# A change to a kernel

A Trainium2 kernel in Tile for eight cores. Each change is traced through the code before it is run; then its result is given, and at the end why.

## The inputs

From the reference program:

~~~python
D_MODEL = 1024
BATCH = 1
SEQ = 512
DEPTH = 1
HEAD_DIM = 64
A_HEADS = 8
A_KV_HEADS = 2
B_HEADS = 8
B_KV_HEADS = 2
WINDOW = 128
BLOCK = 128
GRID_W = 64
ROPE_THETA = 10000.0
N_EXPERTS = 32
TOP_K = 4
D_FF = 1024
MOE_BLOCK = 128
SWIGLU_LIMIT = 7.0
SWIGLU_ALPHA = 1.702
LN_EPS = 1e-5
RMS_EPS = 1e-6
NEG_INF = -1e30
DN_ALPHA = (2.0 * DEPTH) ** 0.25
DN_BETA = (8.0 * DEPTH) ** -0.25
A_Q = A_HEADS * HEAD_DIM
A_KV = A_KV_HEADS * HEAD_DIM
B_Q = B_HEADS * HEAD_DIM
B_KV = B_KV_HEADS * HEAD_DIM
IN_SPLITS = (A_Q, A_KV, A_KV, B_Q, B_KV, B_KV, D_MODEL, D_MODEL)
IN_WIDTH = sum(IN_SPLITS)
IN_OFFSETS = tuple(int(o) for o in np.cumsum(IN_SPLITS)[:-1])
ALIBI_SLOPES = tuple(2.0 ** (-8.0 * (h + 1) / A_HEADS) for h in range(A_HEADS))
kernel_name = "hybrid_window_grid_attn_moe_deepnorm"
~~~

The reference program's inputs, by name, type and shape, before any split over the cores:

~~~text
x: bfloat16 [1, 512, 1024]
ln0_g: bfloat16 [1024]
ln0_b: bfloat16 [1024]
w_in: bfloat16 [1, 1024, 3584]
a_sink: bfloat16 [1, 8]
b_q_norm: bfloat16 [1, 64]
b_k_norm: bfloat16 [1, 64]
w_branch_a: bfloat16 [1, 512, 1024]
w_branch_b: bfloat16 [1, 512, 1024]
w_out: bfloat16 [1, 1024, 1024]
ln1_g: bfloat16 [1, 1024]
ln1_b: bfloat16 [1, 1024]
w_router: bfloat16 [1, 1024, 32]
b_router: bfloat16 [1, 32]
w_gate: bfloat16 [1, 32, 1024, 1024]
b_gate: bfloat16 [1, 32, 1024]
w_up: bfloat16 [1, 32, 1024, 1024]
b_up: bfloat16 [1, 32, 1024]
w_down: bfloat16 [1, 32, 1024, 1024]
b_down: bfloat16 [1, 32, 1024]
ln2_g: bfloat16 [1, 1024]
ln2_b: bfloat16 [1, 1024]
~~~

## The kernel

This version passes the check below.

~~~python
import numpy as np
import concourse.bass as bass
from concourse import mybir
F32 = mybir.dt.float32
BF = mybir.dt.bfloat16
ALU = mybir.AluOpType
ACTF = mybir.ActivationFunctionType
AX = mybir.AxisListType
CORES = ("core_a", "core_b", "hbm")
GROUP = [list(range(8))]
ALPHA = 2.0 ** 0.25
NEG = -1e30
CAP = 128
def input_shard_spec():
    e = (None, CORES, None, None)
    b = (None, CORES, None)
    return {"w_gate": e, "w_up": e, "w_down": e, "b_gate": b, "b_up": b}
def _tables():
    tok = np.arange(512)
    row, col = tok // 64, tok % 64
    inv = 10000.0 ** (-np.arange(16, dtype=np.float64) * (2.0 / 32))
    ang_r = (row[:, None] * inv[None, :]).reshape(4, 128, 16).transpose(1, 0, 2).reshape(128, 64)
    ang_c = (col[:, None] * inv[None, :])[:128]
    ang = np.concatenate([ang_r, ang_c], 1)
    halfm = np.zeros((128, 128))
    p = np.arange(128)
    halfm[p[:, None] % 64 == p[None, :] % 64] = 1.0 / 1024
    ident = np.eye(128)
    f32 = np.concatenate([np.cos(ang), np.sin(ang), halfm, ident], 1).astype(np.float32)
    tri = (p[:, None] < p[None, :]).astype(np.float64)
    ones = np.ones((128, 128))
    iota = np.tile(p[None, :], (128, 1)).astype(np.float64)
    selr = np.zeros((128, 128))
    selr[4:6] = 1.0
    selt = np.zeros((128, 4, 64))
    for t in range(4):
        selt[p, t, t * 16 + p % 16] = 1.0
    bf = np.concatenate([ident, selr, ones, tri, iota, selt.reshape(128, 256)], 1).astype(np.float32)
    k = np.arange(384)[None, :]
    dist = np.abs(p[:, None] + 128 - k)
    bias = np.stack([np.where(dist <= 128, -(2.0 ** -(h + 1)) * dist, NEG) for h in range(8)], 1)
    bias = bias.astype(np.float32).reshape(128, 8 * 384)
    return f32, bf, bias
def build(tc, ins, outs, dbg=None):
    nc = tc.nc
    out = outs[0]
    f32t, bft, biast = _tables()
    f32_d = nc.inline_tensor(f32t, name="tab_f32")
    import ml_dtypes
    bf_d = nc.inline_tensor(bft.astype(ml_dtypes.bfloat16), name="tab_bf")
    bias_d = nc.inline_tensor(biast.astype(ml_dtypes.bfloat16), name="tab_bias")
    x = ins["x"][0]
    w_in = ins["w_in"][0].rearrange("(k p) n -> p k n", p=128)
    from contextlib import ExitStack
    es = ExitStack()
    cst = es.enter_context(tc.tile_pool(name="cst", bufs=1))
    wpool = es.enter_context(tc.tile_pool(name="wp", bufs=13))
    es_p = ExitStack()
    ps = [es_p.enter_context(tc.tile_pool(name="psA", bufs=1, space=bass.MemoryType.PSUM))]
    nbufs = {"bank": 5, "sm": 2, "o": 1}
    def bank(shape, dt=F32, name="bank", tag="bank"):
        return ps[0].tile(shape, dt, name=name, tag=tag, bufs=nbufs[tag])
    def small(shape, dt=F32, name="small"):
        return bank(shape, dt, name, "sm")
    def unit(name):
        return [wpool.tile([128, 4, 1024], BF, name=f"{name}{i}", tag="unit") for i in range(2)]
    def dump(nm, ap):
        if dbg is not None and nm in dbg:
            nc.sync.dma_start(out=dbg[nm], in_=ap)
    pid = nc.sync.partition_id()
    kv = pid // 4
    es_1 = ExitStack()
    es_a = ExitStack()
    pa1 = es_1.enter_context(tc.tile_pool(name="pa1", bufs=1))
    pa = es_a.enter_context(tc.tile_pool(name="pa", bufs=1))
    xt = pa1.tile([128, 4, 1024], BF, name="xt")
    wi = pa1.tile([128, 8, 640], BF, name="wi")
    x_nat = x.rearrange("(t p) d -> p t d", p=128)
    def wslice(dst0, off, n):
        nc.sync.dma_start(out=wi[:, :, dst0:dst0 + n], in_=w_in[:, :, bass.ds(off, n)])
    tf = cst.tile([128, f32t.shape[1]], F32, name="tf")
    tb = cst.tile([128, bft.shape[1]], BF, name="tb")
    gbr = pa1.tile([16, 128], BF, name="gbr")
    gbr1 = pa1.tile([16, 128], BF, name="gbr1")
    grow = pa1.tile([1, 192], BF, name="grow")
    as_row = lambda v: v.rearrange("(o d) -> o d", o=1)
    vecs = [as_row(ins["ln0_g"]), as_row(ins["ln0_b"]), ins["ln1_g"], ins["ln1_b"], ins["ln2_g"], ins["ln2_b"]]
    nc.scalar.dma_start(out=tb[:, 0:384], in_=bf_d[:, 0:384])
    nc.gpsimd.dma_start(out=gbr[0:8, :], in_=ins["ln0_g"].rearrange("(k p) -> k p", p=128))
    nc.gpsimd.dma_start(out=gbr[8:16, :], in_=ins["ln0_b"].rearrange("(k p) -> k p", p=128))
    for t in range(4):
        (nc.sync if t % 2 else nc.scalar).dma_start(out=xt[:, t, :], in_=x_nat[:, t, :])
    wslice(0, 768 + pid * 64, 64)
    wslice(64, 1280 + kv * 64, 64)
    wslice(128, 640 + kv * 64, 64)
    wslice(192, 1408 + kv * 64, 64)
    wslice(256, pid * 64, 64)
    wslice(320, 512 + kv * 64, 64)
    wslice(384, 1536 + pid * 256, 256)
    nc.gpsimd.dma_start(out=grow[:, 0:64], in_=ins["b_q_norm"][0:1, :])
    nc.gpsimd.dma_start(out=grow[:, 64:128], in_=ins["b_k_norm"][0:1, :])
    nc.sync.dma_start(out=tf[:, 0:160], in_=f32_d[:, 0:160])
    nc.sync.dma_start(out=grow[:, 128:129], in_=ins["a_sink"][0:1, bass.ds(pid, 1)])
    biasA = cst.tile([128, 384], BF, name="biasA")
    nc.sync.dma_start(out=biasA[:], in_=bias_d[:, bass.ds(pid * 384, 384)])
    xo = cst.tile([128, 512], BF, name="xo")
    wr = cst.tile([128, 8, 32], BF, name="wr")
    brow = cst.tile([1, 32], BF, name="brow")
    bdn = cst.tile([32, 1024], BF, name="bdn")
    bgr = cst.tile([64, 128], BF, name="bgr")
    brows = cst.tile([128, 1024], BF, name="brows")
    nc.gpsimd.memset(brows[:], 0.0)
    nc.gpsimd.memset(brows[32:33, :], 1.0)
    vrow = cst.tile([8, 512], BF, name="vrow")
    vb = [cst.tile([128, 512], BF, name=nm_) for nm_ in ("g0b", "b0b", "g1b", "b1b", "g2b", "b2b")]
    g0b, b0b, g1b, b1b, g2b, b2b = vb
    smalls = [(gbr1[0:8, :], ins["ln1_g"].rearrange("o (k p) -> (o k) p", p=128)),
              (gbr1[8:16, :], ins["ln1_b"].rearrange("o (k p) -> (o k) p", p=128)),
              (wr[:], ins["w_router"][0].rearrange("(k p) e -> p k e", p=128)),
              (tf[:, 160:416], f32_d[:, 160:416])]
    for h in range(2):
        smalls.append((xo[h * 64:(h + 1) * 64, :], x[bass.ds(pid * 64, 64), h * 512:(h + 1) * 512]))
    for n_ in range(2):
        for h in range(2):
            smalls.append((vb[n_][h * 64:(h + 1) * 64, :], vecs[n_][:, h * 512:(h + 1) * 512].broadcast_to([64, 512])))
    smalls.append((brow[:], ins["b_router"][:, :]))
    for n_ in range(4):
        smalls.append((vrow[2 * n_:2 * n_ + 2, :], vecs[n_ + 2].rearrange("o (h f) -> (o h) f", h=2)))
    smalls.append((tb[:, 384:896], bf_d[:, 384:896]))
    for i, nm in enumerate(("b_gate", "b_up")):
        smalls.append((bgr[i * 32:(i + 1) * 32, :], ins[nm][0].rearrange("e (f p) -> (e f) p", p=128)))
    smalls.append((brows[0:4, :], ins["b_up"][0]))
    smalls.append((bdn[:], ins["b_down"][0]))
    chain = []
    def stream(dst, src):
        d = nc.sync.dma_start(out=dst, in_=src)
        n_ = len(chain)
        depth = 8 if n_ < 18 else 3 if 27 <= n_ < 32 or 40 <= n_ < 46 else 4 if n_ < 76 else 6
        if len(chain) >= depth:
            tc.add_manual_dep(d.ins, chain[-depth].ins.name,
                              mybir.DependencyInfo(mybir.DependencyClass.Sync, mybir.DependencyReason.DATA),
                              reason="bounded backlog")
        chain.append(d)
        for _ in range(min(len(smalls), 1 + len(chain) % 2)):
            dst_, src_ = smalls.pop(0)
            nc.sync.dma_start(out=dst_, in_=src_)
    def stream_mat(dst, m):
        v = m.rearrange("(k p) n -> p k n", p=128)
        for k in range(8):
            stream(dst[k // 4][:, k % 4, :], v[:, k, :])
    wb = unit("wb")
    for h, nm in ((0, "w_branch_a"), (1, "w_branch_b")):
        v = ins[nm][0].rearrange("(s p) n -> p s n", p=64)
        for q in range(4):
            stream(wb[q // 2][h * 64:(h + 1) * 64, 2 * (q % 2):2 * (q % 2) + 2, :], v[:, 2 * q:2 * q + 2, :])
    wo = unit("wo")
    stream_mat(wo, ins["w_out"][0])
    ident, selr, ones, tri, iota = [tb[:, i * 128:(i + 1) * 128] for i in range(5)]
    selt = tb[:, 640:896].rearrange("p (t m) -> p t m", t=4)
    trig = [tf[:, i * 80:(i + 1) * 80] for i in range(2)]
    halfm = tf[:, 160:288]
    identf = tf[:, 288:416]
    mhalf = cst.tile([128, 8], F32, name="mhalf")
    nc.vector.memset(mhalf[:], -0.5)
    def rsqrt(o, v, n):
        nc.gpsimd.tensor_tensor(out=o, in0=v, in1=mhalf[:, 0:n], op=ALU.pow)
    xT = pa.tile([128, 8, 512], BF, name="xT")
    st6 = pa1.tile([128, 4, 2, 6], F32, name="st6")
    mv = pa1.tile([128, 4, 2], F32, name="mv")
    gcf = cst.tile([128, 4, 8], F32, name="gcf")
    gb4 = cst.tile([128, 8, 4], BF, name="gb4")
    nat = pa.tile([128, 4, 6, 64], BF, name="nat")
    kA = pa.tile([128, 512], BF, name="kA")
    nc.gpsimd.memset(nat[:, :, 5, :], 0.0)
    nc.gpsimd.memset(kA[64:128, :], 0.0)
    warm = cst.tile([1, 8], F32, name="warm")
    nc.scalar.activation(warm[:], mhalf[0:1, :], ACTF.Exp)
    gqs = small([128, 128], name="gqs")
    for t in range(4):
        tp = bank([128, 8, 128], BF, name="tp")
        for k in range(8):
            nc.tensor.transpose(tp[:, k, :], xt[:, t, k * 128:(k + 1) * 128], ident)
        nc.scalar.copy(out=xT[:, :, t * 128:(t + 1) * 128], in_=tp[:])
        for h in range(2):
            nc.vector.bn_stats(out=st6[:, t, h, :], in_=xt[:, t, h * 512:(h + 1) * 512])
    gps = small([128, 4, 8], BF, name="gps")
    gpv = gps[:].rearrange("p a k -> p (a k)")
    nc.tensor.transpose(gpv[:, 0:16], gbr[:], ident[0:16, 0:16])
    nc.vector.tensor_copy(out=gcf[:, 0:2], in_=gps[:, 0:2])
    for a in range(2):
        nc.vector.tensor_copy(out=gb4[:, :, 2 * a:2 * a + 2], in_=gps[:, a, :].unsqueeze(2).broadcast_to([128, 8, 2]))
    nc.tensor.matmul(gqs[:], lhsT=ones[0:1, :], rhs=grow[:, 0:128], start=True, stop=True)
    gqk = cst.tile([128, 2, 64], F32, name="gqk")
    nc.scalar.copy(out=gqk[:].rearrange("p a d -> p (a d)"), in_=gqs[:])
    for t in range(4):
        nc.vector.bn_aggr(out=mv[:, t, :], in_=st6[:, t, :, :])
    rstd = pa.tile([128, 4], F32, name="rstd")
    vep = pa1.tile([128, 4], F32, name="vep")
    sv = pa1.tile([128, 4, 3], F32, name="sv")
    nc.vector.tensor_scalar(out=vep[:], in0=mv[:, :, 1], scalar1=1e-5, scalar2=None, op0=ALU.add)
    nc.vector.tensor_scalar(out=sv[:, :, 0], in0=mv[:, :, 0], scalar1=-1.0, scalar2=None, op0=ALU.mult)
    wp_ = pa.tile([128, 8, 640], BF, name="wpr")
    wl = pa.tile([128, 8, 128], BF, name="wl")
    rsqrt(rstd[:], vep[:], 4)
    for k in range(8):
        nc.vector.tensor_scalar(out=wp_[:, k, 0:256], in0=wi[:, k, 0:256], scalar1=gcf[:, 0, k:k + 1], scalar2=None, op0=ALU.mult)
    nc.vector.tensor_mul(out=sv[:, :, 1], in0=vep[:], in1=rstd[:])
    nc.vector.tensor_copy(out=sv[:, :, 2], in_=rstd[:])
    st6r = pa1.tile([128, 4, 3, 2], BF, name="st6r")
    nc.vector.tensor_copy(out=st6r[:, :, :, 0], in_=sv[:])
    nc.vector.tensor_sub(out=st6r[:, :, :, 1], in0=sv[:], in1=st6r[:, :, :, 0])
    for k in range(8):
        nc.vector.scalar_tensor_tensor(out=wl[:, k, :], in0=wi[:, k, 0:128], scalar=gcf[:, 0, k:k + 1], in1=wp_[:, k, 0:128], op0=ALU.mult, op1=ALU.subtract)
    shi = pa.tile([4, 640], BF, name="shi")
    slo = pa.tile([4, 640], BF, name="slo")
    def fold_act(c0, c1):
        for k in range(8):
            nc.scalar.activation(wp_[:, k, c0:c1], wi[:, k, c0:c1], ACTF.Copy, scale=gcf[:, 0, k:k + 1])
    def colsum(c0, c1):
        sA = small([4, 512], name="sA")
        n = c1 - c0
        for k in range(8):
            nc.tensor.matmul(sA[:, 0:n], lhsT=gb4[:, k, :], rhs=wi[:, k, c0:c1], start=(k == 0), stop=(k == 7))
        nc.scalar.copy(out=shi[:, c0:c1], in_=sA[:, 0:n])
        nc.vector.tensor_sub(out=slo[:, c0:c1], in0=sA[:, 0:n], in1=shi[:, c0:c1])
    colsum(0, 256)
    fold_act(256, 384)
    pns = [bank([128, 2, 256], name=f"pn{i}") for i in range(2)]
    for k in range(8):
        for t in range(4):
            nc.tensor.matmul(pns[t // 2][:, t % 2, :], lhsT=xT[:, k, t * 128:(t + 1) * 128], rhs=wp_[:, k, 0:256], start=(k == 0 and t % 2 == 0), stop=False)
    rp = small([6, 512], BF, name="rp")
    for t in range(4):
        tc.keep_in_program_order(nc.tensor.transpose(rp[:, t * 128:(t + 1) * 128], st6r[:, t].rearrange("p a b -> p (a b)"), ident))
    rows = pa.tile([6, 512], BF, name="rows")
    nc.scalar.copy(out=rows[:], in_=rp[:])
    for k in range(8):
        for t in range(4):
            nc.tensor.matmul(pns[t // 2][:, t % 2, 0:128], lhsT=xT[:, k, t * 128:(t + 1) * 128], rhs=wl[:, k, :], start=False, stop=False)
    for t in range(4):
        for sx in (shi, slo):
            nc.tensor.matmul(pns[t // 2][:, t % 2, :], lhsT=rows[0:4, t * 128:(t + 1) * 128], rhs=sx[:, 0:256], start=False, stop=(sx is slo and t % 2 == 1))
    cosG = pa.tile([128, 4, 2, 64], F32, name="cosG")
    sinG = pa.tile([128, 4, 2, 64], F32, name="sinG")
    gsw = pa1.tile([128, 2, 64], F32, name="gsw")
    gv = gqk[:].rearrange("p q (b s j) -> p (q b) s j", s=2, j=16)
    gw = gsw[:].rearrange("p q (b s j) -> p (q b) s j", s=2, j=16)
    nc.gpsimd.tensor_scalar(out=gw[:, :, 0, :], in0=gv[:, :, 1, :], scalar1=-1.0, scalar2=None, op0=ALU.mult)
    nc.gpsimd.tensor_copy(out=gw[:, :, 1, :], in_=gv[:, :, 0, :])
    for i in range(2):
        for tg, gsrc, dst in ((trig[0], gqk, cosG), (trig[1], gsw, sinG)):
            for b in range(2):
                if b == 0:
                    tv = tg[:, 0:64].rearrange("p (t j) -> p t j", t=4).unsqueeze(2).broadcast_to([128, 4, 2, 16])
                else:
                    tv = tg[:, 64:80].unsqueeze(1).unsqueeze(1).broadcast_to([128, 4, 2, 16])
                gb_ = gsrc[:, i, b * 32:(b + 1) * 32].rearrange("p (s j) -> p s j", s=2).unsqueeze(1).broadcast_to([128, 4, 2, 16])
                nc.gpsimd.tensor_mul(out=dst[:, :, i, b * 32:(b + 1) * 32].rearrange("p t (s j) -> p t s j", s=2), in0=tv, in1=gb_)
    def spread(i, dst):
        bp = bank([128, 512], name="bp")
        for h in range(2):
            nc.tensor.matmul(bp[h * 64:(h + 1) * 64, :], lhsT=ident[0:8, 2 * i + h:2 * i + h + 1].broadcast_to([8, 64]), rhs=vrow[:], start=True, stop=True)
        nc.scalar.copy(out=dst[:], in_=bp[:])
    gps1 = small([128, 2, 8], BF, name="gps1")
    nc.tensor.transpose(gps1[:].rearrange("p a k -> p (a k)"), gbr1[:], ident[0:16, 0:16])
    nc.vector.tensor_copy(out=gcf[:, 2:4], in_=gps1[:])
    wrf = cst.tile([128, 8, 2, 32], F32, name="wrf")
    onesf = cst.tile([128, 128], F32, name="onesf")
    nc.gpsimd.memset(onesf[:], 1.0)
    epsr = cst.tile([1, 2, 2], F32, name="epsr")
    nc.gpsimd.memset(epsr[:], 0.0)
    nc.gpsimd.memset(epsr[:, 0, 1:2], 1e-5)
    nc.gpsimd.memset(epsr[:, 1, 1:2], 4e-5)
    for i in range(2):
        nc.gpsimd.tensor_mul(out=wrf[:, :, i, :], in0=wr[:], in1=gcf[:, 2 + i, :].unsqueeze(2).broadcast_to([128, 8, 32]))
    pa2 = es_a.enter_context(tc.tile_pool(name="pa2", bufs=1, reuse_waits="tile"))
    R = pa.tile([128, 512], F32, name="R")
    Rp = small([128, 512], name="Rp")
    nc.tensor.matmul(Rp[:], lhsT=selr[0:6, :], rhs=rows[:], start=True, stop=True)
    colsum(256, 384)
    vt = pa.tile([128, 4, 128], BF, name="vt")
    sq = pa.tile([128, 4, 2, 64], F32, name="sq")
    ms = pa.tile([128, 4, 2], F32, name="ms")
    fs = pa.tile([128, 4, 2], F32, name="fs")
    t1 = pa.tile([128, 4, 128], F32, name="t1")
    t2 = pa.tile([128, 4, 128], F32, name="t2")
    qk = pa.tile([128, 4, 2, 64], F32, name="qk", tag="sq")
    for hh in range(2):
        hs = slice(hh * 2, hh * 2 + 2)
        pq = pns[hh][:, :, 0:128]
        nc.scalar.activation(sq[:, hs].rearrange("p t q d -> p t (q d)"), pq, ACTF.Square)
        nc.vector.tensor_mul(out=t1[:, hs], in0=pq, in1=cosG[:, hs].rearrange("p t q d -> p t (q d)"))
        pqv = pq.rearrange("p t (b s j) -> p t b s j", s=2, j=16)
        sg = sinG[:, hs].rearrange("p t q (b s j) -> p t (q b) s j", s=2, j=16)
        t2v = t2[:, hs].rearrange("p t (b s j) -> p t b s j", s=2, j=16)
        for s in range(2):
            nc.vector.tensor_mul(out=t2v[:, :, :, s, :], in0=pqv[:, :, :, 1 - s, :], in1=sg[:, :, :, s, :])
        if hh == 0:
            nc.scalar.copy(out=R[:], in_=Rp[:])
    rsb = rstd[:].unsqueeze(2).broadcast_to([128, 4, 2])
    nc.vector.reduce_sum(out=ms[:], in_=sq[:], axis=AX.X)
    nc.vector.tensor_mul(out=ms[:], in0=ms[:], in1=rsb)
    nc.vector.tensor_mul(out=ms[:], in0=ms[:], in1=rsb)
    nc.vector.tensor_scalar(out=ms[:], in0=ms[:], scalar1=1.0 / 64, scalar2=1e-6, op0=ALU.mult, op1=ALU.add)
    rsqrt(fs[:].rearrange("p a b -> p (a b)"), ms[:].rearrange("p a b -> p (a b)"), 8)
    nc.vector.tensor_add(out=t1[:], in0=t1[:], in1=t2[:])
    for t in range(4):
        nc.scalar.activation(vt[:, t, :], pns[t // 2][:, t % 2, 128:256], ACTF.Identity, scale=rstd[:, t:t + 1])
    qkA = pa.tile([128, 512], BF, name="qkA")
    def colproj(c0):
        pt = bank([128, 512], name="pt")
        for k in range(8):
            nc.tensor.matmul(pt[:], lhsT=wp_[:, k, c0:c0 + 128], rhs=xT[:, k, :], start=(k == 0), stop=False)
        for sx in (shi, slo):
            nc.tensor.matmul(pt[:], lhsT=sx[:, c0:c0 + 128], rhs=rows[0:4, :], start=False, stop=(sx is slo))
        return pt
    pA = colproj(256)
    nc.vector.scalar_tensor_tensor(out=qkA[:], in0=pA[:], scalar=0.125, in1=R[:], op0=ALU.mult, op1=ALU.mult)
    nc.vector.tensor_mul(out=kA[0:64, :], in0=pA[64:128, :], in1=R[64:128, :])
    skp = small([128, 1], name="skp")
    nc.tensor.matmul(skp[:], lhsT=ones[0:1, :], rhs=grow[:, 128:129], start=True, stop=True)
    sink = cst.tile([128, 1], F32, name="sink")
    nc.vector.tensor_copy(out=sink[:], in_=skp[:])
    nsink = cst.tile([128, 1], F32, name="nsink")
    nc.vector.tensor_scalar(out=nsink[:], in0=sink[:], scalar1=-1.0, scalar2=None, op0=ALU.mult)
    o_ps = bank([128, 512], name="o_ps", tag="o")
    order = [("A", 0), ("A", 1), ("A", 2), ("A", 3), ("B", 0), ("B", 1), ("B", 2), ("B", 3)]
    sc_of = {}
    wsc = []
    def span(kind, t):
        if kind == "B":
            return 0, 4
        return max(t - 1, 0), min(t + 2, 4)
    def scores(i):
        kind, t = order[i]
        k0, k1 = span(kind, t)
        sc = bank([128, 512], name="sc")
        if kind == "B":
            nc.tensor.matmul(sc[:], lhsT=qT[:, t * 128:(t + 1) * 128], rhs=kT[:], start=True, stop=False)
            nc.tensor.matmul(sc[:], lhsT=qlT[:, t * 128:(t + 1) * 128], rhs=kT[:], start=False, stop=True)
        else:
            n = (k1 - k0) * 128
            off = (k0 - (t - 1)) * 128
            nc.tensor.matmul(sc[:, 0:n], lhsT=qkA[:, t * 128:(t + 1) * 128], rhs=kA[:, k0 * 128:k1 * 128], start=True, stop=False)
            nc.tensor.matmul(sc[:, 0:n], lhsT=ident, rhs=biasA[:, off:off + n], start=False, stop=True)
        sc_of[i] = sc
    soft = {}
    def attend1(i):
        kind, t = order[i]
        k0, k1 = span(kind, t)
        nk, n, b3, sc = k1 - k0, (k1 - k0) * 128, i % 3, sc_of.pop(i)
        nm = pa2.tile([128, 1], F32, name="nm", bufs=4)
        mx = pa2.tile([128, 1], F32, name="mx", bufs=4)
        nc.vector.reduce_max(out=mx[:], in_=sc[:, 0:n], axis=AX.X)
        if kind == "A":
            nc.vector.tensor_scalar(out=nm[:], in0=mx[:], scalar1=-1.0, scalar2=nsink[:, 0:1], op0=ALU.mult, op1=ALU.min)
        else:
            nc.vector.tensor_scalar(out=nm[:], in0=mx[:], scalar1=-1.0, scalar2=None, op0=ALU.mult)
        pr = wsc[0][:, b3, :]
        sm = pa2.tile([128, 1], F32, name="sm", bufs=4)
        nc.scalar.activation(pr[:, 0:n], sc[:, 0:n], ACTF.Exp, bias=nm[:, 0:1], accum_out=sm[:, 0:1])
        if kind == "A":
            es_ = pa2.tile([128, 1], F32, name="es_", bufs=2)
            nc.scalar.activation(es_[:], sink[:], ACTF.Exp, bias=nm[:, 0:1])
        soft[i] = (pr, sm, es_ if kind == "A" else None)
    def attend2(i):
        kind, t = order[i]
        k0, k1 = span(kind, t)
        nk, n, b3 = k1 - k0, (k1 - k0) * 128, i % 3
        pr, sm, es_ = soft.pop(i)
        pn_ = wsc[0][:, 3 + b3, :]
        pS = wsc[0][:, 6 + b3, :].rearrange("p (j q) -> p j q", j=4)
        if kind == "A":
            nc.vector.tensor_add(out=sm[:], in0=sm[:], in1=es_[:])
        ri = pa2.tile([128, 1], F32, name="ri", bufs=4)
        nc.vector.reciprocal(out=ri[:], in_=sm[:])
        nc.vector.tensor_scalar(out=pn_[:, 0:n], in0=pr[:, 0:n], scalar1=ri[:, 0:1], scalar2=None, op0=ALU.mult)
        pT = small([128, 4, 128], BF, name="pT")
        for j in range(nk):
            nc.tensor.transpose(pT[:, j, :], pn_[:, j * 128:(j + 1) * 128], ident)
        nc.scalar.copy(out=pS[:, 0:nk, :], in_=pT[:, 0:nk, :])
        c0 = 0 if kind == "A" else 64
        for j in range(nk):
            nc.tensor.matmul(o_ps[c0:c0 + 64, t * 128:(t + 1) * 128], lhsT=vt[:, k0 + j, c0:c0 + 64], rhs=pS[:, j, :], start=(j == 0), stop=(j == nk - 1))
    scx = pa1.tile([128, 4, 1024], BF, name="scx", tag="xt")
    gat = scx[:, 0, :].rearrange("p (i f) -> p i f", i=2)
    grecv = scx[:, 1, :].rearrange("p (r i f) -> p r i f", r=8, i=2)
    def gate(i):
        pg = colproj(384 + 128 * i)
        gt = pa2.tile([128, 512], F32, name="gt", tag="gt", bufs=2)
        nc.vector.tensor_mul(out=gt[:], in0=pg[:], in1=R[:])
        return gt
    fold_act(384, 640)
    for i in range(3):
        scores(i)
    colsum(384, 640)
    wsc.append(pa1.tile([128, 10, 512], BF, name="wsc", tag="wi"))
    nc.vector.tensor_mul(out=fs[:], in0=fs[:], in1=rsb)
    nc.vector.tensor_scalar(out=fs[:, :, 0], in0=fs[:, :, 0], scalar1=0.125, scalar2=None, op0=ALU.mult)
    nc.vector.tensor_mul(out=qk[:].rearrange("p t q d -> p (t q) d"), in0=t1[:].rearrange("p t (q d) -> p (t q) d", q=2),
                         in1=fs[:].rearrange("p t q -> p (t q)").unsqueeze(2).broadcast_to([128, 8, 64]))
    nc.scalar.copy(out=nat[:, :, 0:2, :], in_=qk[:, :, 0, :].unsqueeze(2).broadcast_to([128, 4, 2, 64]))
    nc.scalar.copy(out=nat[:, :, 2, :], in_=qk[:, :, 1, :])
    nc.vector.tensor_sub(out=nat[:, :, 4, :], in0=qk[:, :, 0, :], in1=nat[:, :, 0, :])
    nc.vector.tensor_sub(out=nat[:, :, 3, :], in0=qk[:, :, 1, :], in1=nat[:, :, 2, :])
    attend1(0)
    gts = [gate(0)]
    attend1(1)
    attend2(0)
    scores(3)
    tqA = small([128, 2, 512], BF, name="tqA")
    tqB = small([128, 512], BF, name="tqB")
    qkT = []
    for i, (c, nm_) in enumerate(((0, "qT"), (2, "kT"), (4, "qlT"))):
        tq = tqA[:, i, :] if i < 2 else tqB[:]
        for t in range(4):
            nc.tensor.transpose(tq[:, t * 128:(t + 1) * 128], nat[:, t, c:c + 2, :].rearrange("p c d -> p (c d)"), ident)
        tl = pa.tile([128, 512], BF, name=nm_)
        (nc.scalar.copy if i != 1 else nc.vector.tensor_copy)(out=tl[:], in_=tq)
        qkT.append(tl)
    qT, kT, qlT = qkT
    gts.append(gate(1))
    attend1(2)
    attend2(1)
    scores(4)
    attend1(3)
    attend2(2)
    scores(5)
    scores(6)
    attend1(4)
    attend2(3)
    scores(7)
    attend1(5)
    attend2(4)
    attend1(6)
    attend2(5)
    attend1(7)
    for i in range(2):
        nc.scalar.activation(gat[:, i, :], gts[i][:], ACTF.Tanh, scale=0.5)
    attend2(6)
    oT = scx[:, 2, 0:512]
    nc.vector.tensor_copy(out=oT[:, 0:384], in_=o_ps[:, 0:384])
    with tc.collective(replica_groups=GROUP, shared_outs=[grecv], sems=1, stream="g") as cc:
        inc = 0
        for i in range(2):
            inc += cc.remote_dma_broadcast_einops(grecv[:, :, i, :], gat[:, i, :], remote_sem=cc.sems[0], rearrange="R p (S f) -> S p R f")
        cc.wait_inc(cc.sems[0], inc, acquire=[grecv])
    attend2(7)
    orecv = scx[:, 2, 512:1024].rearrange("p (r f) -> p r f", r=8)
    nc.vector.tensor_copy(out=oT[:, 384:512], in_=o_ps[:, 384:512])
    with tc.collective(replica_groups=GROUP, shared_outs=[orecv], sems=1, stream="o") as cc:
        inc = cc.remote_dma_broadcast_einops(orecv, oT, remote_sem=cc.sems[0], rearrange="R p (S f) -> S p R f")
        cc.wait_inc(cc.sems[0], inc, acquire=[orecv])
    def stats(nm, me, nq, ei):
        pm = bank([128, 2], name="pm")
        nc.tensor.matmul(pm[:], lhsT=onesf[0:1, :], rhs=epsr[:, ei, :], start=True, stop=False)
        for q in range(nq):
            nc.tensor.matmul(pm[:], lhsT=halfm, rhs=me[:, q, :], start=False, stop=(q == nq - 1))
        nmu = cst.tile([128, 1], F32, name=nm + "nmu")
        var = cst.tile([128, 1], F32, name=nm + "var")
        rr = cst.tile([128, 1], F32, name=nm + "rr")
        nc.vector.tensor_scalar(out=nmu[:], in0=pm[:, 0:1], scalar1=-1.0, scalar2=None, op0=ALU.mult)
        nc.vector.scalar_tensor_tensor(out=var[:], in0=nmu[:], scalar=pm[:, 0:1], in1=pm[:, 1:2], op0=ALU.mult, op1=ALU.add)
        rsqrt(rr[:], var[:], 1)
        return nmu, rr
    qs = [slice(q * 256, q * 256 + 256) for q in range(2)]
    def add_stats(nm, dst, ops, ei):
        me = cst.tile([128, 2, 2], F32, name=nm + "me")
        sqj = cst.tile([128, 512], BF, name=nm + "sq", tag="sqj")
        for q in range(2):
            in0, sc_, in1 = ops(qs[q])
            nc.vector.scalar_tensor_tensor(out=dst[:, qs[q]], in0=in0, scalar=sc_, in1=in1, op0=ALU.mult, op1=ALU.add, accum_out=me[:, q, 0:1])
            nc.scalar.activation(sqj[:, qs[q]], dst[:, qs[q]], ACTF.Square, accum_out=me[:, q, 1:2])
        return me
    scp = bank([64, 2, 32], name="scp")
    for k in range(8):
        mm = nc.tensor.matmul(scp[:].rearrange("p i e -> p (i e)"), lhsT=onesf[:, 0:64], rhs=wrf[:, k].rearrange("p i e -> p (i e)"), start=(k == 0), stop=False)
        if k == 0:
            tc.keep_in_program_order(mm)
    nc.tensor.matmul(scp[:, 1, :], lhsT=ones[0:1, 0:64], rhs=brow[:], start=False, stop=True)
    rsc = cst.tile([64, 2, 32], F32, name="rsc")
    nc.scalar.copy(out=rsc[:], in_=scp[:])
    me0 = cst.tile([128, 1, 2], F32, name="me0")
    xoj = cst.tile([128, 512], BF, name="xoj", tag="sqj2")
    xoq = cst.tile([128, 512], BF, name="xoq", tag="sqj")
    tc.keep_in_program_order(nc.scalar.activation(xoj[:], xo[:], ACTF.Identity, accum_out=me0[:, 0, 0:1]))
    tc.keep_in_program_order(nc.scalar.activation(xoq[:], xo[:], ACTF.Square, accum_out=me0[:, 0, 1:2]))
    nmu0, rr0 = stats("l0", me0, 1, 0)
    h0a = cst.tile([128, 512], F32, name="h0a", tag="ha")
    nc.vector.scalar_tensor_tensor(out=h0a[:], in0=xo[:], scalar=nmu0[:, 0:1], in1=g0b[:], op0=ALU.add, op1=ALU.mult)
    nc.vector.scalar_tensor_tensor(out=h0a[:], in0=h0a[:], scalar=rr0[:, 0:1], in1=b0b[:], op0=ALU.mult, op1=ALU.add)
    spread(0, g1b)
    spread(1, b1b)
    heat0 = bank([128, 512], name="heat0")
    for i in range(2):
        nc.tensor.matmul(heat0[:], lhsT=ident, rhs=oT, start=True, stop=True)
    gvs = grecv.rearrange("p r i f -> p (r i) f")
    mer = scx[:, 3, 0:512].rearrange("p (n f) -> p n f", n=8)
    for n4 in range(2):
        ns_ = slice(n4 * 4, n4 * 4 + 4)
        brA = bank([128, 4, 64], name="brA")
        brB = bank([128, 4, 64], name="brB")
        for n in range(4):
            ncol = slice((n4 * 4 + n) * 128, (n4 * 4 + n + 1) * 128)
            for s in range(8):
                nc.tensor.matmul(brA[:, n, :], lhsT=wb[s // 4][0:64, s % 4, ncol], rhs=orecv[0:64, s, :], start=(s == 0), stop=(s == 7))
                nc.tensor.matmul(brB[:, n, :], lhsT=wb[s // 4][64:128, s % 4, ncol], rhs=orecv[64:128, s, :], start=(s == 0), stop=(s == 7))
        m1 = pa2.tile([128, 4, 64], F32, name="m1", tag="m1", bufs=2)
        m2_ = pa2.tile([128, 4, 64], F32, name="m2_", tag="m2", bufs=2)
        nc.vector.scalar_tensor_tensor(out=m1[:], in0=gvs[:, n4 * 4:n4 * 4 + 4, :], scalar=1.0, in1=brA[:], op0=ALU.add, op1=ALU.mult)
        nc.vector.scalar_tensor_tensor(out=m2_[:], in0=gvs[:, 8 + n4 * 4:12 + n4 * 4, :], scalar=1.0, in1=brB[:], op0=ALU.add, op1=ALU.mult)
        nc.vector.tensor_add(out=mer[:, ns_, :], in0=m1[:], in1=m2_[:])
    mix = bank([128, 512], name="mix")
    for k in range(8):
        for h in range(2):
            nc.tensor.matmul(mix[h * 64:(h + 1) * 64, :], lhsT=mer[:, k, :], rhs=wo[k // 4][:, k % 4, h * 512:(h + 1) * 512], start=(k == 0), stop=(k == 7))
    pre = pa2.tile([128, 512], F32, name="pre")
    me1 = add_stats("l1", pre, lambda c: (h0a[:, c], 2.0 * ALPHA, mix[:, c]), 1)
    ht = [bank([128, 2, 128], name=f"ht{i}") for i in range(2)]
    for j in range(4):
        nc.tensor.transpose(ht[j // 2][:, j % 2, :], pre[:, j * 128:(j + 1) * 128], identf)
    nmu1, rr1 = stats("l1", me1, 2, 1)
    hT = pa2.tile([128, 4, 128], F32, name="hT", tag="gt", bufs=2)
    nc.vector.tensor_copy(out=hT[:, 0:2], in_=ht[0][:])
    nc.scalar.copy(out=hT[:, 2:4], in_=ht[1][:])
    h1 = cst.tile([128, 512], F32, name="h1")
    h1b = cst.tile([128, 512], BF, name="h1b")
    nc.vector.scalar_tensor_tensor(out=h1[:], in0=pre[:], scalar=nmu1[:, 0:1], in1=g1b[:], op0=ALU.add, op1=ALU.mult)
    lg = bank([64, 32], name="lg")
    for h in range(2):
        for j in range(4):
            nc.tensor.matmul(lg[:], lhsT=hT[:, j, h * 64:(h + 1) * 64], rhs=wrf[:, h * 4 + j, 0, :], start=(h == 0 and j == 0), stop=(h == 1 and j == 3))
    lgs = cst.tile([64, 32], F32, name="lgs")
    nc.vector.scalar_tensor_tensor(out=lgs[:], in0=rsc[:, 0, :], scalar=nmu1[0:64, 0:1], in1=lg[:], op0=ALU.mult, op1=ALU.add)
    nc.vector.scalar_tensor_tensor(out=lgs[:], in0=lgs[:], scalar=rr1[0:64, 0:1], in1=rsc[:, 1, :], op0=ALU.mult, op1=ALU.add)
    es_p.close()
    ps[0] = es.enter_context(tc.tile_pool(name="psB", bufs=1, space=bass.MemoryType.PSUM))
    nbufs["bank"] = 8
    es_a.close()
    es_1.close()
    pb = es.enter_context(tc.tile_pool(name="pb", bufs=1, reuse_waits="tile"))
    xs = pb.tile([128, 4, 8, 128], BF, name="xs")
    h1all = pb.tile([128, 4, 1024], BF, name="h1all")
    cx = pb.tile([128, 4, 4], F32, name="cx")
    rsr = [pb.tile([128, 4, 512], BF, name=f"rsr{h}") for h in range(2)]
    top = cst.tile([64, 8], F32, name="top")
    nc.vector.max(out=top[:], in_=lgs[:])
    ntop = cst.tile([64, 1], F32, name="ntop")
    nc.vector.tensor_scalar(out=ntop[:], in0=top[:, 0:1], scalar1=-1.0, scalar2=None, op0=ALU.mult)
    ex = cst.tile([64, 32], F32, name="ex")
    nc.scalar.activation(ex[:], lgs[:], ACTF.Exp, bias=ntop[:, 0:1])
    nc.vector.scalar_tensor_tensor(out=h1b[:], in0=h1[:], scalar=rr1[:, 0:1], in1=b1b[:], op0=ALU.mult, op1=ALU.add)
    exm = cst.tile([64, 32], F32, name="exm")
    esum = cst.tile([64, 1], F32, name="esum")
    nc.vector.scalar_tensor_tensor(out=exm[:], in0=lgs[:], scalar=top[:, 3:4], in1=ex[:], op0=ALU.is_ge, op1=ALU.mult, accum_out=esum[:, 0:1])
    nc.vector.reciprocal(out=esum[:], in_=esum[:])
    comb = cst.tile([64, 32], F32, name="comb")
    nc.vector.tensor_scalar(out=comb[:], in0=exm[:], scalar1=esum[:, 0:1], scalar2=None, op0=ALU.mult)
    with tc.collective(replica_groups=GROUP, shared_outs=[cx[:]], sems=1, stream="c") as cc:
        inc = cc.remote_dma_broadcast_einops(cx[:], comb[:], remote_sem=cc.sems[0], rearrange="R (t p) (S e) -> S (R p) t e", sizes={"p": 16})
        cc.wait_inc(cc.sems[0], inc, acquire=[cx[:]])
    for h in range(2):
        hs = slice(h * 512, (h + 1) * 512)
        with tc.collective(replica_groups=GROUP, shared_outs=[h1all[:, :, hs]], sems=1, stream=f"h{h}") as cc:
            inc = cc.remote_dma_broadcast_einops(h1all[:, :, hs], h1b[h * 64:(h + 1) * 64, :], remote_sem=cc.sems[0],
                                                 repeat="R (t p) f -> S (R p) t f", sizes={"p": 16})
            cc.wait_inc(cc.sems[0], inc, acquire=[h1all[:, :, hs]])
    ctp = bank([32, 64], name="ctp")
    nc.tensor.transpose(ctp[:], comb[:], identf[0:64, 0:64])
    ctb = cst.tile([32, 64], BF, name="ctb")
    nc.scalar.copy(out=ctb[:], in_=ctp[:])
    h1a = cst.tile([128, 512], F32, name="h1a", tag="ha")
    tc.keep_in_program_order(nc.vector.scalar_tensor_tensor(out=h1[:], in0=h1[:], scalar=rr1[:, 0:1], in1=b1b[:], op0=ALU.mult, op1=ALU.add))
    nc.scalar.mul(h1a[:], h1[:], ALPHA)
    gu = [[pb.tile([128, 8, 128], BF, name=f"gu{i}{b}") for b in range(2)] for i in range(2)]
    sgs = [pb.tile([128, 8, 128], BF, name=f"sg{b}") for b in range(2)]
    nc.scalar.activation(warm[:], mhalf[0:1, :], ACTF.Sigmoid)
    yTs = [pb.tile([128, 4, 128], BF, name=f"yT{h}") for h in range(2)]
    for h in range(2):
        nc.gpsimd.memset(yTs[h][:], 0.0)
    for b in range(2):
        nc.gpsimd.memset(sgs[b][:], 0.0)
        for i in range(2):
            tc.keep_in_program_order(nc.vector.memset(gu[i][b][:], 0.0))
    onehot = pb.tile([128, 4, 128], BF, name="onehot")
    nc.gpsimd.tensor_copy(out=onehot[:], in_=ident[:, 0:4].unsqueeze(2).broadcast_to([128, 4, 128]))
    nc.gpsimd.memset(onehot[32:33, :, :], 1.0)
    heat = bank([128, 512], name="heat")
    spread(2, g2b)
    spread(3, b2b)
    for i in range(4):
        nc.tensor.matmul(heat[:], lhsT=ident, rhs=g1b[:], start=True, stop=True)
    msk = pb.tile([128, 4, 4], BF, name="msk")
    nc.vector.tensor_scalar(out=msk[:], in0=cx[:], scalar1=0.0, scalar2=None, op0=ALU.is_gt)
    cm = pb.tile([128, 4, 4], BF, name="cm")
    nc.vector.memset(cm[:, 0, :], 0.0)
    for t in range(1, 4):
        nc.vector.tensor_add(out=cm[:, t, :], in0=cm[:, t - 1, :], in1=msk[:, t - 1, :])
    rk = bank([128, 20], name="rk")
    fl = lambda a: a.rearrange("p t e -> p (t e)")
    nc.tensor.matmul(rk[:, 0:16], lhsT=tri, rhs=fl(msk[:]), start=True, stop=False)
    nc.tensor.matmul(rk[:, 0:16], lhsT=ones, rhs=fl(cm[:]), start=False, stop=True)
    nc.tensor.matmul(rk[:, 16:20], lhsT=ones, rhs=cm[:, 3, :], start=True, stop=False)
    nc.tensor.matmul(rk[:, 16:20], lhsT=ones, rhs=msk[:, 3, :], start=False, stop=True)
    for i in range(2):
        tc.keep_in_program_order(nc.tensor.matmul(heat[:], lhsT=tri, rhs=g1b[:], start=True, stop=True))
    cnt = pb.tile([1, 5], mybir.dt.int32, name="cnt")
    nc.vector.tensor_scalar(out=cnt[:, 0:4], in0=rk[0:1, 16:20], scalar1=1.0, scalar2=float(CAP), op0=ALU.max, op1=ALU.min)
    nc.vector.reduce_max(out=cnt[:, 4:5], in_=rk[0:1, 16:20], axis=AX.X)
    rnk = pb.tile([128, 4, 4], F32, name="rnk")
    bigm = pb.tile([128, 4, 4], F32, name="bigm")
    nc.vector.tensor_scalar(out=bigm[:], in0=msk[:], scalar1=-1024.0, scalar2=1024.0, op0=ALU.mult, op1=ALU.add)
    nc.vector.tensor_add(out=fl(rnk[:]), in0=rk[:, 0:16], in1=fl(bigm[:]))
    engs = (nc.tensor, nc.scalar, nc.vector)
    sel = [pb.tile([128, 4, 128], BF, name=f"sel{t}") for t in range(4)]
    for e in range(4):
        for t in range(4):
            nc.vector.tensor_scalar(out=sel[t][:, e, :], in0=iota, scalar1=rnk[:, t, e:e + 1], scalar2=None, op0=ALU.is_equal)
    shp = {}
    lds, ns = nc.values_load_multi_w_load_instructions(cnt[0:1, 0:4], engines=[g.engine for g in engs], min_val=1, max_val=128,
        skip_runtime_bounds_check_because="the vector engine clamps the counts to [1, CAP] before the load")
    for eng in engs:
        for e in range(4):
            shp[eng, e] = eng.shape_register(e)
        pat = [[(1, ns[e])] if eng is nc.tensor else [(1, ns[e]), (128, 4)] for e in range(4)]
        eng.move_shape([shp[eng, e] for e in range(4)], pat)
    shp1 = [nc.vector.shape_register(4 + e) for e in range(4)]
    nc.vector.move_shape(shp1, [[(1, ns[e])] for e in range(4)])
    top_cnt = nc.values_load(cnt[0:1, 4:5], min_val=0, max_val=512)
    dyn = lambda eng, e, ap: ap.shape_from_register(shp[eng, e])
    cxb = pb.tile([128, 4, 4], BF, name="cxb")
    cxl = pb.tile([128, 4, 4], BF, name="cxl")
    nc.vector.tensor_copy(out=cxb[:], in_=cx[:])
    nc.vector.tensor_sub(out=cxl[:], in0=cx[:], in1=cxb[:])
    def gather(es_):
        for k4, e in [(a, b) for a in range(2) for b in es_]:
            px = bank([128, 4, 128], name="px")
            for k in range(4):
                kk = k4 * 4 + k
                for t in range(4):
                    nc.tensor.matmul(dyn(nc.tensor, e, px[:, k, :]), lhsT=h1all[:, t, kk * 128:(kk + 1) * 128], rhs=dyn(nc.tensor, e, sel[t][:, e, :]), start=(t == 0), stop=(t == 3))
            o_ = xs[:, e, k4 * 4:k4 * 4 + 4, :]
            if k4:
                nc.scalar.activation(dyn(nc.scalar, e, o_), dyn(nc.scalar, e, px[:]), ACTF.Copy)
            else:
                nc.vector.tensor_copy(out=dyn(nc.vector, e, o_), in_=dyn(nc.vector, e, px[:]))
    wsl = pb.tile([128, 4], F32, name="wsl")
    def slot_weights():
        wps = bank([128, 4], name="wps")
        for e in range(4):
            for t in range(4):
                nc.tensor.matmul(wps[:, e:e + 1], lhsT=sel[t][:, e, :], rhs=cxb[:, t, e:e + 1], start=(t == 0), stop=False)
                nc.tensor.matmul(wps[:, e:e + 1], lhsT=sel[t][:, e, :], rhs=cxl[:, t, e:e + 1], start=False, stop=(t == 3))
        nc.vector.tensor_copy(out=wsl[:], in_=wps[:])
    selT = pb.tile([128, 4, 4, 128], BF, name="selT")
    bgf = cst.tile([128, 2, 4, 8], F32, name="bgf")
    bgp = bank([128, 64], BF, name="bgp")
    nc.tensor.transpose(bgp[:], bgr[:], ident[0:64, 0:64])
    nc.vector.tensor_copy(out=bgf[:].rearrange("p i e f -> p (i e f)"), in_=bgp[:])
    ys = pb.tile([128, 4, 1024], BF, name="ys")
    part = pb.tile([128, 4, 1024], BF, name="part", tag="xs")
    pacc = pb.tile([128, 4, 1024], BF, name="pacc")
    acts, downs = {}, {}
    def load_gu(e):
        wg, wu = unit(f"wg{e}"), unit(f"wu{e}")
        stream_mat(wg, ins["w_gate"][0, e])
        stream_mat(wu, ins["w_up"][0, e])
        return wg, wu
    def load_d(e):
        wd = unit(f"wd{e}")
        v = ins["w_down"][0, e].rearrange("(k p) n -> p k n", p=128)
        if e < 3:
            stream_mat(wd, ins["w_down"][0, e])
            downs[e] = lambda f, h: wd[f // 4][:, f % 4, h * 512:(h + 1) * 512]
        else:
            hv = [w_[:].rearrange("p k n -> p (k n)").rearrange("p (f n) -> p f n", f=8) for w_ in wd]
            for h in range(2):
                for q in range(4):
                    stream(hv[h][:, 2 * q:2 * q + 2, :], v[:, 2 * q:2 * q + 2, h * 512:(h + 1) * 512])
            downs[e] = lambda f, h: hv[h][:, f, :]
    dv1 = lambda e, ap: ap.shape_from_register(shp1[e])
    def proj(e, i, w_, f4):
        pg = bank([128, 4, 128], name="pg")
        for f in range(4):
            ff = f4 * 4 + f
            fs_ = slice(ff * 128, (ff + 1) * 128)
            if i:
                nc.tensor.matmul(dyn(nc.tensor, e, pg[:, f, :]), lhsT=brows[:, fs_], rhs=dyn(nc.tensor, e, onehot[:, e, :]), start=True, stop=False)
            for k in range(8):
                nc.tensor.matmul(dyn(nc.tensor, e, pg[:, f, :]), lhsT=w_[k // 4][:, k % 4, fs_],
                                 rhs=dyn(nc.tensor, e, xs[:, e, k, :]), start=(i == 0 and k == 0), stop=(k == 7))
        return pg
    def gate(e, wg):
        g2, sg = gu[0][e % 2], sgs[e % 2]
        for f4 in range(2):
            fs_ = slice(f4 * 4, f4 * 4 + 4)
            pg = proj(e, 0, wg, f4)
            for f in range(4):
                ff = f4 * 4 + f
                nc.vector.tensor_scalar(out=dv1(e, g2[:, ff, :]), in0=dv1(e, pg[:, f, :]), scalar1=bgf[:, 0, e, ff:ff + 1], scalar2=7.0, op0=ALU.add, op1=ALU.min)
            nc.scalar.activation(dyn(nc.scalar, e, sg[:, fs_]), dyn(nc.scalar, e, g2[:, fs_]), ACTF.Sigmoid, scale=1.702)
        for f4 in range(2):
            fs_ = slice(f4 * 4, f4 * 4 + 4)
            nc.vector.tensor_mul(out=sg[:, fs_], in0=sg[:, fs_], in1=g2[:, fs_])
        acts[e] = sg
    def up(e, wu):
        uc, sg = gu[1][e % 2], acts[e]
        at = pb.tile([128, 8, 128], BF, name="at", bufs=2)
        for f4 in range(2):
            fs_ = slice(f4 * 4, f4 * 4 + 4)
            pg = proj(e, 1, wu, f4)
            nc.vector.tensor_scalar(out=dyn(nc.vector, e, uc[:, fs_]), in0=dyn(nc.vector, e, pg[:]), scalar1=8.0, scalar2=-6.0, op0=ALU.min, op1=ALU.max)
            nc.vector.tensor_mul(out=at[:, fs_], in0=uc[:, fs_], in1=sg[:, fs_])
        acts[e] = at
    def gate_up(e):
        wg, wu = load_gu(e)
        gate(e, wg)
        up(e, wu)
    def down(e, h, py, fs_):
        for f in fs_:
            tc.keep_in_program_order(nc.tensor.matmul(py[:], lhsT=acts[e][:, f, :], rhs=downs[e](f, h), start=(f == 0), stop=(f == 7)))
        if 7 in fs_:
            nc.scalar.activation(ys[:, e, h * 512:(h + 1) * 512], py[:], ACTF.Identity, scale=wsl[:, e:e + 1])
    def down_t(e, h):
        pyT = bank([128, 4, 128], name="pyT")
        for nb in range(4):
            for f in range(8):
                nc.tensor.matmul(dyn(nc.tensor, e, pyT[:, nb, :]), lhsT=downs[e](f, h)[:, nb * 128:(nb + 1) * 128],
                                 rhs=dyn(nc.tensor, e, acts[e][:, f, :]), start=(f == 0), stop=(f == 7))
        if h:
            nc.scalar.activation(dyn(nc.scalar, e, yTs[h][:]), dyn(nc.scalar, e, pyT[:]), ACTF.Copy)
        else:
            nc.vector.tensor_copy(out=dyn(nc.vector, e, yTs[h][:]), in_=dyn(nc.vector, e, pyT[:]))
    def turn(e, h):
        py = bank([128, 4, 128], BF, name="py")
        for nb in range(4):
            nc.tensor.transpose(py[:, nb, :], yTs[h][:, nb, :], ident)
        nc.scalar.activation(ys[:, e, h * 512:(h + 1) * 512], py[:].rearrange("p a b -> p (a b)"), ACTF.Identity, scale=wsl[:, e:e + 1])
    def transp(e):
        pt_ = bank([128, 4, 128], BF, name="pt_")
        for t in range(4):
            nc.tensor.transpose(pt_[:, t, :], sel[t][:, e, :], ident)
        nc.scalar.copy(out=selT[:, e], in_=pt_[:])
    def combine(es_, h, dst, prev):
        hs = slice(h * 512, (h + 1) * 512)
        pos = [bank([128, 512], name=f"po{t}") for t in range(4)]
        for e in es_:
            for t in range(4):
                first = e == es_[0]
                if prev is not None and t % 2:
                    nc.tensor.matmul(pos[t][:], lhsT=ident, rhs=prev[:, t, hs], start=True, stop=False)
                    first = False
                mm = nc.tensor.matmul(pos[t][:], lhsT=selT[:, e, t, :], rhs=ys[:, e, hs], start=first, stop=(e == es_[-1]))
                if prev is not None:
                    tc.keep_in_program_order(mm)
        for t in range(4):
            po = pos[t]
            if t % 2:
                nc.scalar.copy(out=dst[:, t, hs], in_=po[:])
            elif prev is None:
                nc.vector.tensor_copy(out=dst[:, t, hs], in_=po[:])
            else:
                nc.vector.tensor_add(out=dst[:, t, hs], in0=po[:], in1=prev[:, t, hs])
    gather((0, 1))
    gate_up(0)
    slot_weights()
    gather((2, 3))
    gate_up(1)
    load_d(0)
    for h in range(2):
        down_t(0, h)
    wg2, wu2 = load_gu(2)
    gate(2, wg2)
    for h in range(2):
        turn(0, h)
    for e in range(4):
        transp(e)
    load_d(1)
    up(2, wu2)
    for h in range(2):
        down_t(1, h)
    load_d(2)
    wg3, wu3 = load_gu(3)
    load_d(3)
    for h in range(2):
        turn(1, h)
        down_t(2, h)
    turn(2, 0)
    combine((0, 1, 2), 0, pacc, None)
    turn(2, 1)
    gate(3, wg3)
    combine((0, 1, 2), 1, pacc, None)
    up(3, wu3)
    py3 = [bank([128, 512], name=f"py3{h}") for h in range(2)]
    for h in range(2):
        down(3, h, py3[h], range(8))
    ovf = unit("ovf")[0]
    xc = gu[0][0]
    sc_sel, sc_selT = gu[1][0][:, 0:4, :], gu[1][0][:, 4:8, :]
    wdb = ovf[:, 0, :]
    wgb, wub = [ovf[:, i, :].rearrange("p (k n) -> p k n", k=8) for i in (1, 2)]
    yc = ovf[:, 3, :]
    tmp = pb.tile([128, 8, 128], BF, name="tmp", tag="at", bufs=2)
    rsh = pb.tile([128, 4], F32, name="rsh")
    ycf = pb.tile([128, 1024], F32, name="ycf", tag="fin")
    wsc1 = pb.tile([128, 1], F32, name="wsc1")
    cwe = pb.tile([128, 2, 4], BF, name="cwe")
    bge = pb.tile([128, 2, 8], F32, name="bge")
    with tc.If(top_cnt > CAP):
        with tc.For_i(0, 4, 1) as e:
            one = bass.ds(e, 1)
            nc.vector.tensor_copy(out=rsh[:].unsqueeze(2), in_=rnk[:, :, one])
            nc.vector.tensor_copy(out=cwe[:, 0].unsqueeze(2), in_=cxb[:, :, one])
            nc.vector.tensor_copy(out=cwe[:, 1].unsqueeze(2), in_=cxl[:, :, one])
            nc.vector.tensor_copy(out=bge[:].unsqueeze(2), in_=bgf[:, :, one, :])
            with tc.For_i(0, (top_cnt - 1) // CAP, 1):
                nc.vector.tensor_scalar(out=rsh[:], in0=rsh[:], scalar1=-float(CAP), scalar2=None, op0=ALU.add)
                for t in range(4):
                    nc.vector.tensor_scalar(out=sc_sel[:, t, :], in0=iota, scalar1=rsh[:, t:t + 1], scalar2=None, op0=ALU.is_equal)
                wp1 = bank([128, 1], name="wp1")
                for t in range(4):
                    nc.tensor.matmul(wp1[:], lhsT=sc_sel[:, t, :], rhs=cwe[:, 0, t:t + 1], start=(t == 0), stop=False)
                    nc.tensor.matmul(wp1[:], lhsT=sc_sel[:, t, :], rhs=cwe[:, 1, t:t + 1], start=False, stop=(t == 3))
                nc.vector.tensor_copy(out=wsc1[:], in_=wp1[:])
                with tc.For_i(0, 8, 1) as k:
                    px = bank([128, 128], name="px")
                    for t in range(4):
                        nc.tensor.matmul(px[:], lhsT=h1all[:, t, bass.ds(k * 128, 128)], rhs=sc_sel[:, t, :], start=(t == 0), stop=(t == 3))
                    nc.vector.tensor_copy(out=xc[:, bass.ds(k, 1), :], in_=px[:].unsqueeze(1))
                pt_ = bank([128, 4, 128], BF, name="pt_")
                for t in range(4):
                    nc.tensor.transpose(pt_[:, t, :], sc_sel[:, t, :], ident)
                nc.scalar.copy(out=sc_selT, in_=pt_[:])
                nc.vector.memset(ycf[:], 0.0)
                with tc.For_i(0, 8, 1) as f:
                    fs_ = bass.ds(f * 128, 128)
                    nc.gpsimd.dma_start(out=wgb, in_=ins["w_gate"][0, one].rearrange("o (k p) n -> p (o k) n", p=128)[:, :, fs_])
                    nc.gpsimd.dma_start(out=wub, in_=ins["w_up"][0, one].rearrange("o (k p) n -> p (o k) n", p=128)[:, :, fs_])
                    nc.gpsimd.dma_start(out=wdb, in_=ins["w_down"][0, one].rearrange("o p n -> (o p) n")[fs_, :])
                    pg = bank([128, 2, 128], name="pg")
                    for i, w_ in enumerate((wgb, wub)):
                        for k in range(8):
                            nc.tensor.matmul(pg[:, i, :], lhsT=w_[:, k, :], rhs=xc[:, k, :], start=(k == 0), stop=(k == 7))
                        nc.vector.tensor_scalar(out=tmp[:, i, :], in0=pg[:, i, :], scalar1=bge[:, i, bass.ds(f, 1)], scalar2=7.0, op0=ALU.add, op1=ALU.min)
                    nc.scalar.activation(tmp[:, 2, :], tmp[:, 0, :], ACTF.Sigmoid, scale=1.702)
                    nc.vector.tensor_scalar(out=tmp[:, 1, :], in0=tmp[:, 1, :], scalar1=-7.0, scalar2=1.0, op0=ALU.max, op1=ALU.add)
                    nc.vector.tensor_mul(out=tmp[:, 2, :], in0=tmp[:, 2, :], in1=tmp[:, 0, :])
                    nc.vector.tensor_mul(out=tmp[:, 3, :], in0=tmp[:, 1, :], in1=tmp[:, 2, :])
                    for h in range(2):
                        hs = slice(h * 512, (h + 1) * 512)
                        py = bank([128, 512], name="py")
                        nc.tensor.matmul(py[:], lhsT=tmp[:, 3, :], rhs=wdb[:, hs], start=True, stop=True)
                        nc.vector.tensor_add(out=ycf[:, hs], in0=py[:], in1=ycf[:, hs])
                nc.scalar.activation(yc, ycf[:], ACTF.Identity, scale=wsc1[:, 0:1])
                with tc.For_i(0, 4, 1) as t:
                    for h in range(2):
                        hs = slice(h * 512, (h + 1) * 512)
                        po = bank([128, 512], name="po")
                        nc.tensor.matmul(po[:], lhsT=sc_selT[:, bass.ds(t, 1), :].rearrange("p o m -> p (o m)"), rhs=yc[:, hs], start=True, stop=True)
                        pv = pacc[:, bass.ds(t, 1), hs].rearrange("p o m -> p (o m)")
                        nc.vector.tensor_add(out=pv, in0=po[:], in1=pv)
    def reduce_scatter(h):
        with tc.collective(replica_groups=GROUP, shared_outs=[rsr[h][:]], sems=1, stream=f"r{h}") as cc:
            inc = cc.remote_dma_broadcast_einops(rsr[h][:], part[:, :, h * 512:(h + 1) * 512], remote_sem=cc.sems[0],
                                                 rearrange="R (S p) t f -> S (R p) t f", sizes={"p": 16})
            cc.wait_inc(cc.sems[0], inc, acquire=[rsr[h][:]])
    for h in range(2):
        combine((3,), h, part, pacc)
        reduce_scatter(h)
    acc = [bank([128, 256], name=f"acc{q}") for q in range(2)]
    for h in range(2):
        hs = slice(h * 64, (h + 1) * 64)
        for q in range(2):
            cs = slice(q * 256, (q + 1) * 256)
            nc.tensor.matmul(acc[q][hs, :], lhsT=ctb[:], rhs=bdn[:, h * 512 + q * 256:h * 512 + (q + 1) * 256], start=True, stop=False)
            for t in range(4):
                nc.tensor.matmul(acc[q][hs, :], lhsT=selt[:, t, :], rhs=rsr[h][:, t, cs], start=False, stop=(t == 3))
    fin = pb.tile([128, 1024], F32, name="fin", tag="fin")[:, 0:512]
    me2 = add_stats("l2", fin, lambda c: (acc[c.start // 256][:], 1.0, h1a[:, c]), 0)
    nmu2, rr2 = stats("l2", me2, 2, 0)
    fo = pb.tile([128, 512], BF, name="fo")
    nc.vector.scalar_tensor_tensor(out=fin[:], in0=fin[:], scalar=nmu2[:, 0:1], in1=g2b[:], op0=ALU.add, op1=ALU.mult)
    for q in range(2):
        nc.vector.scalar_tensor_tensor(out=fo[:, qs[q]], in0=fin[:, qs[q]], scalar=rr2[:, 0:1], in1=b2b[:, qs[q]], op0=ALU.mult, op1=ALU.add)
    ev = pb.tile([128, 8, 512], BF, name="ev", tag="h1all")
    ov = out[0].rearrange("(r p) d -> p r d", p=64)
    for q in range(2):
        cs = slice(q * 256, (q + 1) * 256)
        with tc.collective(replica_groups=GROUP, shared_outs=[ev[:, :, cs]], sems=1, stream=f"f{q}") as cc:
            inc = cc.remote_dma_broadcast_einops(ev[:, :, cs], fo[:, cs], remote_sem=cc.sems[0], repeat="R p f -> S p R f")
            cc.wait_inc(cc.sems[0], inc, acquire=[ev[:, :, cs]])
    for q in range(2):
        for h in range(2):
            (nc.sync if h else nc.scalar).dma_start(out=ov[:, :, h * 512 + q * 256:h * 512 + (q + 1) * 256], in_=ev[h * 64:(h + 1) * 64, :, q * 256:(q + 1) * 256])
    es.close()
def kernel(tc, ins, outs):
    build(tc, ins, outs)
~~~

## The check

Each version is built for the chip and then run in the instruction-level simulator with its race detector on. The run must end, and the outputs must be finite and agree with the reference within bounds. A version can fail by a data race, a semaphore race, a deadlock, NaN or inf, wrong values, a read of memory that it has not written, or a refusal by the build. The simulator fills memory that was never written with NaN and refuses most reads of bytes that still belong to an earlier tile. Tile gives a tile its slot at its first write; tiles of one tag take their slots in the order in which the code first writes them, while other ready work may be reordered; a deadlock over slots is found when the kernel is built. The race detector takes semaphore waits and drains, with what follows from them, as order. Queue order serves between TensorE's matmuls and transposes, except in the row-tile case below; on another engine it does not order a compute instruction's write after an earlier compute instruction's read, whatever the distance. It also counts as data races, when nothing orders them, two engines on one PSUM bank and 32-partition quadrant, reads included; two matmuls from different row tiles of one tiling mode into one bank and quadrant; and two Pool instructions in which different Q7 cores both read or both write the same 16 partitions, the cores being counted from each operand's start partition. A wait on an engine's compute instruction covers its earlier compute instructions. Most reads of SBUF or PSUM bytes last written under another tensor's name are refused, padding included.

## Change 1, to the kernel above

~~~diff
--- before.py
+++ after.py
@@ -135,13 +135,13 @@
     def stream(dst, src):
         d = nc.sync.dma_start(out=dst, in_=src)
         n_ = len(chain)
-        depth = 8 if n_ < 18 else 3 if 27 <= n_ < 32 or 40 <= n_ < 46 else 4 if n_ < 76 else 6
+        depth = 8 if n_ < 18 else 4 if n_ < 76 else 6
         if len(chain) >= depth:
             tc.add_manual_dep(d.ins, chain[-depth].ins.name,
                               mybir.DependencyInfo(mybir.DependencyClass.Sync, mybir.DependencyReason.DATA),
                               reason="bounded backlog")
         chain.append(d)
-        for _ in range(min(len(smalls), 1 + len(chain) % 2)):
+        for _ in range(min(len(smalls), 1 if len(chain) % 3 else 0)):
             dst_, src_ = smalls.pop(0)
             nc.sync.dma_start(out=dst_, in_=src_)
     def stream_mat(dst, m):
~~~

### Trace

1. Hunk one sets `depth`: formerly 3 for `27 <= n_ < 32` and `40 <= n_ < 46`, now 4 there. It touches only which chain entry `tc.add_manual_dep` names. Hunk two alters how many entries of `smalls` each `stream` call pops: formerly `1 + len(chain) % 2`, now 1, or 0 when `len(chain)` is a multiple of 3. It touches the small loads into `gbr1`, `wr`, `tf`, `xo`, `vb`, `brow`, `vrow`, `tb`, `bgr`, `brows` and `bdn`. No tag, shape or bank changes.

2. Depth, by hand. At `n_ = 0..7` the test `len(chain) >= depth` is false with depth 8. At `n_ = 8`, `chain[-8]` is entry 0. At `n_ = 18`, depth 4 names entry 14. At `n_ = 27` it now names entry 23 where it named 24. At `n_ = 45` it names 41; at `n_ = 76`, depth 6 names 70. Could this make a cycle? Every edge points from a later DMA to an earlier one on the same `nc.sync` queue, so the edge closes no loop by itself. The weight buffers take their data order from Tile's own tracking of the `unit` slots, not from this edge. The hunk alters backlog only.

3. Count of `smalls`. The initial list has 4 (indices 0 to 3: `gbr1` twice, `wr`, `tf[:, 160:416]`). `xo` adds 2 (4, 5). `vb[n_]` for `n_` 0 and 1 adds 4 (6 to 9). `brow` is 10. `vrow` adds 4 (11 to 14). `tb[:, 384:896]` is 15. `bgr` adds 2 (16, 17). `brows` is 18 and `bdn` 19. The total is 20.

4. Pops before the compute code. `wb` makes 2 x 4 = 8 `stream` calls, and `stream_mat(wo, ...)` makes 8 more, so 16 calls come first. Old rule: lengths 1 and 2 pop 2 and 1, three per pair; length 12 reaches 18, length 13 reaches 20. Everything was issued during the `wo` loads. New rule: lengths 3, 6, 9, 12, 15 pop none; the other 11 pop one each. Indices 0 to 10 go out, the last being `brow` at length 16. Indices 11 to 19 stay in the list.

5. When do they go out? The next `stream` call in the code is inside `load_gu(0)`, from `gate_up(0)`, after `gather((0, 1))`. Lengths 17, 19, 20, 22 pop the four `vrow` pieces; 23 pops `tb[:, 384:896]`; 25 and 26 pop `bgr`; 28 pops `brows`; 29 pops `bdn`.

6. Is `vrow` read earlier? `spread(0, g1b)` stands ahead of the `brA`/`brB` loop and runs `rhs=vrow[:]`. `spread(1, b1b)` and later `spread(2, g2b)` do likewise. Does anything else write `vrow`? It has no memset; the only writers are the four pending entries. Tile tracks dependencies in the order the instructions are traced, so a read traced before its write gets no wait on it; the later write would instead be ordered after the read. The matmul therefore takes rows never written.

7. `tb` columns 384 to 895 hold `tri`, `iota` and `selt`. Only `tb[:, 0:384]` is loaded at the start. `lhsT=tri` in the `rk` matmul and `in0=iota` in the `sel` build both precede `load_gu(0)`, so these also read unwritten bytes. `selt` is first used at the final `acc` matmuls, after length 23.

8. `bgr` is read by `nc.tensor.transpose(bgp[:], bgr[:], ...)` before `gather((0, 1))`, again ahead of its loads at lengths 25 and 26. `brows` is read by `proj` with `i` set in `up(0, wu)`, after all 16 streams of `load_gu(0)`; length 28 precedes that, and the two memsets come before it. `bdn` is read at the very end. Those two close.

9. Reads of the popped entries: `gbr1`, `wr`, `xo`, `g0b`, `b0b`, `brow` and `halfm`/`identf` in `tf` are all issued by length 16, so the first part of the kernel stays whole.

10. Weighing. The depth hunk is harmless on the printed lines. The pop hunk starves `vrow`, the tail of `tb` and `bgr` of their loads before their reads, on every schedule, because the program order itself is reversed. The first met is `vrow` in `spread(0, g1b)`, a tile with no write at all before its read. The simulator would fill it with NaN or refuse the read; the builder might instead object to a tile without a slot, which the printed lines do not settle. The forecast is a read of never-written memory.

Verdict before the run: it reads memory that it has not written, or goes out of bounds (chance of passing: 2 in 100).

### Result

The version read memory that it had not written, or went out of bounds.

~~~text
concourse.bass_interp.WorkerFailure: Worker process crashed during simulation: 1 (exit code 1), 2 (exit code 1), 3 (exit code 1), 4 (exit code 1), 5 (exit code 1), 6 (exit code 1), 7 (exit code 1), 8 (exit code 1)
Worker 1 raised RuntimeError: Attempt to read data for sbuf tensor vrow_146 (id: 20) accessed memory that's uninitialized
(The other workers' errors are in this exception's `raised`, and on stderr.)
~~~

## Trying a fix

Step 6 found it: `vrow_146` is the tile `vrow`, read by `spread` with none of its loads issued; worker 1 reports it. Steps 7 and 8 give the same slip for `tb` and `bgr`. The leftovers of `smalls` must be issued before these reads, hence directly after the `wo` streams.

~~~diff
--- before.py
+++ after.py
@@ -156,4 +156,7 @@
     wo = unit("wo")
     stream_mat(wo, ins["w_out"][0])
+    while smalls:
+        dst_, src_ = smalls.pop(0)
+        nc.sync.dma_start(out=dst_, in_=src_)
     ident, selr, ones, tri, iota = [tb[:, i * 128:(i + 1) * 128] for i in range(5)]
     selt = tb[:, 640:896].rearrange("p (t m) -> p t m", t=4)
~~~

After the 16 streams, 11 entries are out and the loop issues the other 9, so all 20 writes precede every read in program order and Tile can order them. The slower popping and the uniform depths stay. The loop adds no tile, slot or space. The nine loads go out behind the `wo` streams on `nc.sync`, which wait on no later compute, so a deadlock is unlikely. A second hidden fault is the small remaining risk. Chance of passing: 95 in 100.

The patched version passed the check.

The run confirms that the missing loads were the fault; the patched version was not run on a chip. The patch cures it: the nine loads are now traced ahead of their readers, so Tile makes each reader wait for the load that it needs. "The leftovers of `smalls` must be issued before these reads" is too wide: `brows` and `bdn` could have stayed for `load_gu(0)`, as steps 5 and 8 show. The patch gives up the slower popping for the last nine entries. The `depth` hunk was not tested alone.

## Why change 1 failed

The deciding rule is Tile's: it orders accesses as they are traced, so a load traced after a read cannot feed it. Before the change, `1 + len(chain) % 2` emptied the list by length 13, ahead of every reader.

A chip would be harmed too (not run): `g1b` and `b1b` would be built from whatever SBUF held, and `tri`, `iota` and `bgr` would be read likewise.

The trace in hindsight. The forecast was right, and by the true cause. Steps 4 to 6 decided it, and their counts for the new rule hold. One sentence of step 4, "Everything was issued during the `wo` loads", is wrong: under the old rule 12 of the 20 loads went out with the `wb` loads and only the last 8 with the `wo` loads; nothing rests on it. The result settles step 10's doubt: the build let the kernel through and the simulator refused the read. The message does not show the further early reads of steps 7 and 8 (`tri`, `iota`, `bgr`), but they are real in the code. The patched version has none of them, since the nine remaining loads are issued directly after the 16 streams. It keeps the changed `depth` and passes, which agrees with step 2.

To carry over. When a change slows the rate at which a side list of loads is drained inside another helper, count how many entries have gone out before each first reader in program order, because Tile cannot order a read after a write traced later.
